# A change to a kernel

A Trainium2 kernel in raw Bass. Each change is traced through the code before it is run; then its result is given, and at the end why.

## The inputs

From the reference program:

~~~python
D_MODEL = 1024
BATCH = 1
SEQ = 128
DEPTH = 1
DEC_BATCH = 1
DEC_SEQ = 512
PAST_LEN = 128
GRID_W = 64
ROPE_BASE = 10000.0
RET_HEADS = 4
RET_DK = 128
RET_DV = 256
RET_CHUNK = 128
DIFF_HEADS = 8
DIFF_DH = 64
Q_BLOCK = 128
FFN_HIDDEN = -(-8 * D_MODEL // (3 * 256)) * 256
RET_QK_W = RET_HEADS * RET_DK
RET_V_W = RET_HEADS * RET_DV
DIFF_QK_W = DIFF_HEADS * 2 * DIFF_DH
DIFF_V_W = DIFF_HEADS * 2 * DIFF_DH
W_IN_COLS = 2 * RET_QK_W + 2 * RET_V_W + 2 * DIFF_QK_W + DIFF_V_W + 2 * D_MODEL
RMS_EPS = 1e-6
GN_EPS = 1e-5
kernel_name = "hybrid_retention_diffattn_dit_step"
~~~

The reference program's inputs, by name, type and shape:

~~~text
x_prompt: float32 [1, 128, 1024]
x_sample: float32 [1, 512, 1024]
state_ret_fwd: float32 [1, 1, 4, 128, 256]
state_ret_bwd: float32 [1, 1, 4, 128, 256]
cache_diff_k: float32 [1, 1, 128, 8, 2, 64]
cache_diff_v: float32 [1, 1, 128, 8, 128]
c: float32 [1, 1024]
c_ctx: float32 [1024]
norm1_g: float32 [1, 1024]
norm2_g: float32 [1, 1024]
w_ada: float32 [1, 1024, 6144]
b_ada: float32 [1, 6144]
w_in: float32 [1, 1024, 8192]
b_gate: float32 [1, 2048]
ret_decay_fwd: float32 [1, 4]
ret_decay_bwd: float32 [1, 4]
ret_gn_g: float32 [1, 1024]
w_ret_out: float32 [1, 1024, 1024]
diff_lambda_q1: float32 [1, 64]
diff_lambda_k1: float32 [1, 64]
diff_lambda_q2: float32 [1, 64]
diff_lambda_k2: float32 [1, 64]
diff_subln_g: float32 [1, 128]
w_diff_out: float32 [1, 1024, 1024]
w_o: float32 [1, 1024, 1024]
w_ffn_gate: float32 [1, 1024, 2816]
w_ffn_up: float32 [1, 1024, 2816]
w_ffn_down: float32 [1, 2816, 1024]
final_norm_g: float32 [1024]
~~~

## The kernel

This version passes the check below. Parts that the changes do not touch are left out, as marked.

~~~python
from contextlib import ExitStack
import numpy as np
import concourse.bass as bass
from concourse import mybir
F32 = mybir.dt.float32
F32R = mybir.dt.float32r
ACT = mybir.ActivationFunctionType
ALU = mybir.AluOpType
AX = mybir.AxisListType
P = 128
D = 1024
KT = D // P
LAT_TILES = 4
TILES = 5
LAT = LAT_TILES * P
TOK = TILES * P
HALF = TOK // 2
UC = 256
BANK = 512
RH = 4
RDV = 256
DH = 8
DHD = 64
# ... lines 24 to 31 left out
PHASES = [("qk_r", 4, "act", "act"), ("v_r", 4, "act", "act"), ("g_r", 4, "act", "act"),
          ("gate_r", 4, "act", "act"), ("gate_d", 4, "act", "act"), ("ret_out", 4, "dve", "dve"),
          ("q_d", 4, "act", "act"), ("k_d", 4, "act", "act"), ("v_d", 4, "act", "act"),
# ... lines 35 to 37 left out
def lay_out_phases():
    first, count, reader, before, start = {}, {}, {}, {}, {}
    unit, total = 0, {"act": 2, "dve": 2}
    last = [("act", 2), ("dve", 2)]
    for name, n, *readers in PHASES:
        first[name], count[name], reader[name] = unit, n, readers
        before[name] = list(last)
        start[name] = dict(total)
        same = readers[0] == readers[1]
        for s in range(2):
            last[s] = (readers[s], total[readers[s]] + (2 * n - 2 + 2 * s if same else n))
        for e in set(readers):
            total[e] += 2 * n if same else n
        unit += n
    return first, count, reader, before, start
FIRST, COUNT, READER, BEFORE, START = lay_out_phases()
ADA_FIRST = {"gate_r": 0, "gate_d": 4, "ret_out": 8, "v_d": 12}
AHEAD = 1
# ... lines 56 to 63 stand in the diff
    if r[0] == r[1]:
        return i * 4 + (START[name][r[0]] + 2 * par + j + 1)
    return i * 2 + (START[name][r[par]] + j + 1)
def unit_of(name, i, par):
# ... lines 68 to 75 stand in the diff
        ctx.enter_context(nc.sbuf_tensor("arena", [P, arena_bytes // 4], F32))
        origin = nc.sbuf_base - arena_bytes
        def at(name, kb, shape, dt=F32):
            return nc.alloc_sbuf_tensor_at(name, shape, dt, offset=origin + int(kb * KB))
        def small(name, shape, dt=F32):
            return ctx.enter_context(nc.sbuf_tensor(name, shape, dt))
        def sem(name):
            return ctx.enter_context(nc.semaphore(name))
        H, W, A, B, Y, M, S = 0, 40, 88, 128, 148, 168, 188
        h_hi = at("h_hi", H, [P, KT, TOK], F32R)
        h_lo = at("h_lo", H + 20, [P, KT, TOK], F32R)
        mod_rows = at("mod_rows", H + 24, [2, 2 * D])
# ... lines 88 to 94 stand in the diff
        mix_lo = at("mix_lo", H + 20, [P, KT, TOK], F32R)
        h2_hi = at("h2_hi", H, [P, KT, TOK], F32R)
        h2_lo = at("h2_lo", H + 20, [P, KT, TOK], F32R)
        w_raw = [at(f"w_raw{s}", W + 8 * s, [P, KT, UC]) for s in range(2)]
        w_hi = [at(f"w_hi{s}", W + 16 + 8 * s, [P, KT, UC], F32R) for s in range(2)]
        w_lo = [at(f"w_lo{s}", W + 32 + 8 * s, [P, KT, UC], F32R) for s in range(2)]
        x_nat = at("x_nat", A, [P, TILES, D])
# ... lines 102 to 106 left out
        lam_in = at("lam_in", A + 31, [P, 4, DHD])
        lam_mul = at("lam_mul", A + 32, [P, 2, DHD])
        qk_r = at("qk_r", A, [P, 2 * RH, TOK])
        v_r = at("v_r", A + 20, [P, TILES, D])
        yg_hi = at("yg_hi", A, [P, KT, TOK], F32R)
        yg_lo = at("yg_lo", A + 20, [P, KT, TOK], F32R)
        qk_d = at("qk_d", A, [P, 2 * DH, TOK])
        od_hi = at("od_hi", A, [P, KT, TOK], F32R)
        od_lo = at("od_lo", A + 20, [P, KT, TOK], F32R)
        hid_hi = at("hid_hi", A, [P, KT, TOK], F32R)
        hid_lo = at("hid_lo", A + 20, [P, KT, TOK], F32R)
        rope = at("rope", B, [P, 2, LAT])
        swapped = at("swapped", B + 4, [P, 2, LAT])
        rope_tmp = at("rope_tmp", B + 8, [P, 2, LAT])
        g_r = at("g_r", B, [P, TILES, D])
        v_d = at("v_d", B, [P, TILES, D])
        gate_row = at("gate_row", B, [P, 4, D])
        fin_g = at("fin_g", B + 16, [P, D])
        ada_a = [at(f"ada_a{s}", Y + 8 * s if s < 5 else H + 8 * (s - 5), [P, KT, UC]) for s in range(8)]
        y_nat = at("y_nat", Y, [P, TILES, D])
        gate_d = at("gate_d", Y, [P, KT, TOK])
        x1 = at("x1", Y, [P, TILES, D])
        k_fb = at("k_fb", M, [P, 2, TILES, P])
        q_fb = at("q_fb", M + 5, [P, 2, LAT_TILES, P])
        state = at("state", M + 9, [P, 2, LAT_TILES, RDV])
        s_ends = at("s_ends", M + 17, [P, 2, RDV])
        mixT = at("mixT", M, [P, KT, TOK])
        diag_r = at("diag_r", M, [P, TILES, P])
        silu_g = at("silu_g", M, [P, 2, TOK])
        hid_f = at("hid_f", M + 5, [P, 2, TOK])
        gated = at("gated", M + 10, [P, 4, UC])
        junk2 = at("junk2", M + 16, [P, D])
        kc_T = at("kc_T", S, [P, DH, P])
        decay = at("decay", S + 4, [P, RH, P])
        w_q = at("w_q", S + 6, [P, 2, RH, P])
        v_cache = at("v_cache", S + 4, [P, D])
        hf = at("hf", S + 10, [P, 3, TOK])
        ada_b = [at(f"ada_b{s}", S + 4 + 4 * s, [P, KT // 2, UC]) for s in range(2)]
        ada_acc = at("ada_acc", S + 12, [P, 2, 2, UC])
        k_head = at("k_head", S + 10, [P, TOK])
# ... lines 147 to 149 left out
        junk_o = at("junk_o", S + 8, [P, P])
        aT = at("aT", S + 10, [P, 3, TILES, P])
        ident = small("ident", [P, P])
        cols = small("cols", [P, ROWS])
        mod = small("mod", [P, 48, 2])
        silu_c = small("silu_c", [P, KT, 2])
        sc = small("sc", [P, KT, 2])
        stats = small("stats", [P, 40])
        rstd = small("rstd", [P, 40])
        pos_col = small("pos_col", [P, 2])
        w_k = small("w_k", [P, 2, RH])
# ... lines 161 to 167 stand in the diff
        ones_col = small("ones_col", [P, 1])
        mean_var = stats[:, :].rearrange("p (n c) -> p n c", c=2)
# ... lines 170 to 175 stand in the diff
            return x.rearrange("p (b c) -> p b c", b=2)
        def one_tile(x, n):
            return x[:, bass.ds(n, 1), :].rearrange("p a (b c) -> p (a b) c", b=2)
        w_landed = [sem(f"w_landed{s}") for s in range(2)]
        w_hi_done, w_lo_done = sem("w_hi_done"), sem("w_lo_done")
        mm_done = sem("mm_done")
        freed = {"act": sem("freed_act"), "dve": sem("freed_dve")}
        ld_ident, ld_rows, ld_x, ld_kc = sem("ld_ident"), sem("ld_rows"), sem("ld_x"), sem("ld_kc")
        ld_tab, ld_rope, ld_scal, ld_vc = sem("ld_tab"), sem("ld_rope"), sem("ld_scal"), sem("ld_vc")
        ld_x1, ld_fin = sem("ld_x1"), sem("ld_fin")
        ada_a_in = [sem(f"ada_a_in{s}") for s in range(8)]
        ada_b_in = [sem(f"ada_b_in{s}") for s in range(2)]
        r_ctx_out, vd_stored, k_stored, stored = sem("r_ctx_out"), sem("vd_stored"), sem("k_stored"), sem("stored")
        rows_T = sem("rows_T")
        cols_ready = sem("cols_ready")
        kc_ps, kc_done = sem("kc_ps"), sem("kc_done")
        setup_a, setup_v = sem("setup_a"), sem("setup_v")
        dve_step = sem("dve_step")
        sub_ready = sem("sub_ready")
        ada_row_ps, ada_row, ada_cols = sem("ada_row_ps"), sem("ada_row"), sem("ada_cols")
        ada_pre = sem("ada_pre")
        ada_step = sem("ada_step")
        norm = {n: {q: sem(f"{n}_{q}") for q in ("sums", "mean", "root", "scaled")}
                for n in ("norm1", "normy", "normo", "norm2", "normf")}
        n2t = {n: {q: sem(f"{n}_{q}") for q in ("ps", "f", "f2", "hi", "lo", "scale")} for n in ("h", "yg", "od", "h2")}
        rope_in, rope_mul = sem("rope_in"), sem("rope_mul")
        rope_done = sem("rope_done")
        r_k, r_kT, r_kfb, r_s, r_dec = sem("r_k"), sem("r_kT"), sem("r_kfb"), sem("r_s"), sem("r_dec")
        r_q, r_s0, r_kv, r_ends, r_state = sem("r_q"), sem("r_s0"), sem("r_kv"), sem("r_ends"), sem("r_state")
# ... lines 205 to 213 stand in the diff
        hid_h, hid_l = sem("hid_h"), sem("hid_l")
        y_done = sem("y_done")
        def act_split(act, unit, s):
            act.wait_ge(w_landed[s], (unit - s) * 8 + 16)
            act.wait_ge(mm_done, unit * 2 - 2 + AHEAD)
            act.activation(w_hi[s][:, :, :], w_raw[s][:, :, :], ACT.Copy).then_inc(w_hi_done, 1)
        def dve_split(dve, unit, s):
# ... lines 221 to 223 left out
        def pe_wait_unit(pe, name, i, par):
            r, val = BEFORE[name][par]
            pe.wait_ge(freed[r], val)
# ... lines 227 to 229 left out
        def sums_over_partitions(pe, slot, out):
            for m in range(2):
                for c in range(2):
                    last = pe.matmul(out[:, 2 * m + c:2 * m + c + 1], ada_acc[:, slot, c, m * P:(m + 1) * P],
                                     ones_col[:, :], start=True, stop=True)
            return last
        def pe_ada_sums(pe, name, i, par):
            pe.wait_ge(ada_step, i * 32 + (16 * (ADA_FIRST[name] + par) + 32))
            return sums_over_partitions(pe, par, bank(4 * par + 3, 4, HALF))
        def pe_T_unit(pe, name, i, par, hi, lo, split=None):
            for j in range(2):
                cs = slice(j * P, (j + 1) * P)
                for k in range(KT):
                    if split and par == 0 and j == 0:
                        pe.wait_ge(split[0], split[1] + k + 1)
                    for n, (w, x) in enumerate(((w_lo[par], hi), (w_hi[par], lo), (w_hi[par], hi))):
                        for h in range(2):
                            last = pe.matmul(bank(4 * par + 2 * j + h, HALF), w[:, k, cs],
# ... lines 248 to 252 left out
        def pe_N_unit(pe, name, i, par, hi, lo, kt=KT, split=None):
            for t in range(TILES):
                ts = slice(t * P, (t + 1) * P)
# ... lines 256 to 270 left out
        def pe_to_T(pe, which, src, diagonals=None):
# ... lines 272 to 290 left out
        def act_to_T_shifted(act, which, hi, shift):
            q = n2t[which]
            def modulate(k):
# ... lines 294 to 296 left out
                out, x, scale, bias = modulated(which, shift, k, 1, slice(LAT, TOK))
                act.activation(out, x, ACT.Identity, scale=scale, bias=bias).then_inc(q["f"], 1)
            act.wait_ge(q["scale"], 1)
            modulate(0)
            for k in range(KT):
# ... lines 302 to 305 left out
                act.activation(hi[:, k, :], hf[:, k % 3, :], ACT.Copy).then_inc(q["hi"], 1)
        def dve_to_T_shifted(dve, which, hi, lo, shift):
            q = n2t[which]
            dve.wait_ge(q["scale"], 1)
            for k in range(KT + 2):
                if k < KT:
# ... lines 312 to 314 left out
                    out, x, scale, bias = modulated(which, shift, k, 0, slice(0, LAT))
                    dve.tensor_scalar(out, x, scale, bias, ALU.mult, ALU.add).then_inc(q["f2"], 1)
# ... lines 317 to 320 left out
        def act_to_T(act, which, hi, scale):
            q = n2t[which]
            for k in range(KT):
                act.wait_ge(q["ps"], k + 1)
                act.activation(hi[:, k, :], in_pair(k), ACT.Copy, scale=scale(k)).then_inc(q["hi"], 1)
        def dve_to_T(dve, which, hi, lo, scale):
            q = n2t[which]
            for k in range(KT):
                dve.wait_ge(q["hi"], k + 1)
                dve.scalar_tensor_tensor(lo[:, k, :], in_pair(k), scale(k), hi[:, k, :].bitcast(F32),
                                         ALU.mult, ALU.subtract).then_inc(q["lo"], 1)
# ... lines 332 to 344 left out
        def _(sp):
# ... lines 346 to 348 left out
            sp.dma_start(x_nat[:, 0:LAT_TILES, :], a["x_sample"][0].rearrange("(t p) c -> p t c", p=P)).then_inc(ld_x, 16)
            sp.dma_start(x_nat[:, LAT_TILES, :], a["x_prompt"][0]).then_inc(ld_x, 16)
# ... lines 351 to 392 left out
            sp.wait_ge(k_stored, 16)
            sp.wait_ge(r_ctx_out, RH * 32)
        @block.gpsimd
        def _(pool):
            pool.dma_start(ident[:, :], a["const_ident"]).then_inc(ld_ident, 16)
# ... lines 398 to 412 left out
            def swap_halves(name, qk, size, first, tile0, i, par):
                pool.wait_ge(freed["act"], freed_after(name, i, par, 1))
                pool.wait_ge(rope_done, i * 2 + (first + par + AHEAD))
                tile = i * 4 + (tile0 + 2 * par)
                for r in range(0, P, size):
                    f = r + size if (r // size) % 2 == 0 else r - size
                    pool.dma_start(swapped[r:r + size, :, :], qk[f:f + size, bass.ds(tile, 2), 0:LAT]).then_inc(rope_in, 16)
            with pool.Fori(0, 2) as i:
# ... lines 421 to 424 left out
            def load_ends(h):
                for n, src in enumerate(("state_ret_fwd", "state_ret_bwd")):
                    pool.dma_start(s_ends[:, n, :], a[src][0, 0, bass.ds(h, 1)].rearrange("h k v -> k (h v)")).then_inc(r_s0, 16)
            def weigh_queries(h):
                q = qk_r[:, bass.ds(h, 1), 0:LAT].rearrange("p a (c i) -> p (a c) i", i=P)
                for n in range(2):
                    w = w_q[:, n, bass.ds(h, 1), :].to_broadcast([P, LAT_TILES, P])
                    pool.tensor_tensor(q_fb[:, n, :, :], q, w, ALU.mult).then_inc(r_q, 1)
            def place_ends():
                for n, c in enumerate((0, LAT_TILES - 1)):
# ... lines 435 to 439 left out
            with pool.Fori(0, RH - 1) as h:
# ... lines 441 to 448 left out
            for name in ("gate_r", "gate_d", "ret_out"):
                with pool.Fori(0, 2) as i:
# ... lines 451 to 454 left out
            load_ada("v_d", 0, 0)
            for name, first, tile0 in (("q_d", 4, 0), ("k_d", 8, DH)):
                with pool.Fori(0, 2) as i:
                    for par in range(2):
                        swap_halves(name, qk_d, P // 4, first, tile0, i, par)
            for i, par in ((0, 1), (1, 0), (1, 1)):
                load_ada("v_d", i, par)
            pool.wait_ge(ada_step, 16 * 17)
# ... lines 463 to 483 stand in the diff
                pool.tensor_tensor(diag[:, n, :, :], ident[:, :].unsqueeze(1).to_broadcast([P, 4, P]),
                                  mod[:, m:m + 4, (n // 2) % 2:(n // 2) % 2 + 1].to_broadcast([P, 4, P]), ALU.mult).then_inc(gb_diag, 1)
            pool.wait_ge(mix_sum, KT)
            pool.dma_start(x1[:, 0:LAT_TILES, :], a["x_sample"][0].rearrange("(t p) c -> p t c", p=P)).then_inc(ld_x1, 16)
            pool.dma_start(x1[:, LAT_TILES, :], a["x_prompt"][0]).then_inc(ld_x1, 16)
            pool.dma_start(fin_g[:, :], a["final_norm_g"].partition_broadcast(P)).then_inc(ld_fin, 16)
        @block.tensor
        def _(pe):
            pe.wait_ge(ld_ident, 16)
            pe.wait_ge(ld_rows, 8 * 16)
            pe.transpose(bank(6, ROWS), rows[0:ROWS, :], ident[0:ROWS, 0:ROWS]).then_inc(rows_T, 1)
            pe.wait_ge(ld_kc, 16)
            for h in range(DH):
                last = pe.transpose(bank(4 + h // 4, P, (h % 4) * P), k_cache[:, h * P:(h + 1) * P], ident[:, :])
# ... lines 498 to 500 left out
            def mod_columns(group, start, stop):
                pe.wait_ge(ada_row, group)
                for m in range(start, stop):
                    last = pe.transpose(bank(7, 2, 2 * m), mod_rows[0:2, m * P:(m + 1) * P], ident[0:2, 0:2])
                last.then_inc(ada_cols, 1)
            pe.wait_ge(freed["act"], 2)
            for n in range(6):
                if n == 5:
                    mod_columns(1, 0, 8)
                    pe.wait_ge(ada_pre, 32)
                    for m in range(2):
                        sums_over_partitions(pe, m, bank(7, 4, 2 * (12 + 2 * m)))
                pe.wait_ge(ada_a_in[n], 16)
                for k in range(KT):
                    last = pe.matmul(psum[0:2, n * UC:(n + 1) * UC], silu_c[:, k, :], ada_a[n][:, k, :],
# ... lines 516 to 536 left out
            def states_and_outputs(h, next_too):
# ... lines 538 to 540 left out
                for s in range(4):
# ... lines 542 to 544 left out
                    pe.matmul(bank(4 + s % 2, RDV), k_fb[:, 0, f, :], v_chunk(f), start=True, stop=True)
                    pe.matmul(bank(4 + s % 2, RDV, RDV), k_fb[:, 1, b, :], v_chunk(b), start=True, stop=True).then_inc(r_kv, 1)
# ... lines 547 to 550 left out
                for p_, c in enumerate(OUT_ORDER):
                    pe.wait_ge(r_y, h * TILES + (AHEAD + max(0, p_ - 1)))
                    out = bank(6 + p_ % 2, RDV)
                    if c < LAT_TILES:
                        pe.wait_ge(r_state, h * 3 + (2 if c in (1, 2) else 3))
                        if c in (0, LAT_TILES - 1):
# ... lines 557 to 559 left out
                    pe.matmul(out, s_dec[:, c, :], v_chunk(c), start=(c == LAT_TILES), stop=True).then_inc(r_out, 1)
# ... lines 561 to 563 left out
            with pe.Fori(0, RH - 1) as h:
# ... lines 565 to 575 left out
            pe_dense(pe, "q_d", pe_T_unit, h_hi, h_lo)
            pe_dense(pe, "k_d", pe_T_unit, h_hi, h_lo)
            pe_dense(pe, "v_d", pe_N_unit, h_hi, h_lo)
            pe.wait_ge(freed["act"], START["diff_out"]["act"])
            pe.wait_ge(rope_done, 12 + AHEAD)
            for h in range(DH):
                last = pe.transpose(bank(6 + h // 4, P, (h % 4) * P), qk_d[:, DH + h, LAT:TOK], ident[:, :])
# ... lines 583 to 645 stand in the diff
                pe.matmul(bank(n), ones[:, :], diag[:, n, :, :].rearrange("p a b -> p (a b)"),
                          start=True, stop=True).then_inc(gb_ps, 1)
            pe.wait_ge(norm["normo"]["scaled"], TILES)
            pe.wait_ge(gb_row, 8)
            pe_to_T(pe, "od", o_nat)
            pe_dense(pe, "diff_out", pe_T_unit, od_hi, od_lo, split=(n2t["od"]["lo"], 0))
            pe_dense(pe, "w_o", pe_N_unit, mix_hi, mix_lo, split=(mix_l, 0))
# ... lines 653 to 662 left out
        def _(act):
            load_rows(act, packed[4:])
            primes = iter(range(16))
            def set_table(func, **kw):
                n = next(primes)
                return act.activation(prime[:, n:n + 1], ident[:, 0:1], func, **kw)
            act.wait_ge(rows_T, 1)
            act.activation(cols[:, :], bank(6, ROWS), ACT.Copy).then_inc(cols_ready, 1)
            for n, row in enumerate((ROW_C, ROW_CCTX)):
                act.activation(silu_c[:, :, n], bank(6, KT, row), ACT.Silu).then_inc(freed["act"], 1)
            def sums(which, src, waste):
                for t in range(TILES):
                    if t:
                        act.wait_ge(norm[which]["sums"], t)
                    act.activation(waste[:, :], src[:, t, :], ACT.Square, accum_out=stats[:, t:t + 1]).then_inc(norm[which]["sums"], 1)
            def block_sums(which, done0):
                def evacuate(i, par):
                    for t in range(TILES):
                        if t in (0, LAT_TILES):
                            act.wait_ge(x1_done, i * 4 + (done0 + 2 * par + (1 if t == 0 else 2) + AHEAD))
                        act.wait_ge(norm[which]["sums"], i * (2 * TILES) + (par * TILES + t + AHEAD))
                        act.activation(junk2[:, 0:UC], x1[:, t, bass.ds(i * (2 * UC) + par * UC, UC)], ACT.Square,
                                       accum_out=stats[:, bass.ds(i * 2 + (t * 4 + par), 1)]).then_inc(norm[which]["sums"], 1)
# ... lines 686 to 693 left out
            act.activation(kc_T[:, :, :].rearrange("p a b -> p (a b)"), psum[:, 4 * BANK:6 * BANK], ACT.Copy).then_inc(kc_done, 1)
            act.wait_ge(setup_v, 1)
            act.activation(w_k[:, :, :], gam_c[:, :, :], ACT.Exp, scale=-1.0).then_inc(setup_a, 1)
            act.wait_ge(setup_v, 2)
            act.activation(stats[:, 8:16], gam_c[:, :, :].rearrange("p a b -> p (a b)"), ACT.Ln).then_inc(setup_a, 1)
            act.wait_ge(setup_v, 4)
            act.activation(lamv[:, 0:2], lamv[:, 0:2], ACT.Exp).then_inc(setup_a, 1)
            act.activation(gam_c[:, :, :], lg[:, :, :], ACT.Exp, scale=float(P)).then_inc(setup_a, 1)
            act.wait_ge(setup_v, 6)
            act.activation(w_k[:, :, :], w_k[:, :, :], ACT.Exp).then_inc(setup_a, 1)
            act.activation(decay[:, :, :], decay[:, :, :], ACT.Exp).then_inc(setup_a, 1)
            for n in range(2):
                for h in range(RH):
                    act.activation(w_q[:, n, h, :], row_pos[:, n, :], ACT.Exp, scale=lg[:, n, h:h + 1]).then_inc(setup_a, 1)
            def evacuate_rows(u, v):
                act.wait_ge(ada_row_ps, v)
                act.activation(mod_rows[:, u * UC:v * UC], psum[0:2, u * UC:v * UC], ACT.Copy).then_inc(ada_row, 1)
            evacuate_rows(0, 4)
            act.wait_ge(w_landed[0], 16)
            act.activation(w_hi[0][:, :, :], w_raw[0][:, :, :], ACT.Copy).then_inc(w_hi_done, 1)
# ... lines 714 to 729 left out
            def copy_T(name, dst, tile0, scale):
                def evacuate(i, par):
                    for j in range(2):
                        act.wait_ge(mm_done, ready(name, i, par, j))
                        act.activation(one_tile(dst, i * 4 + (tile0 + 2 * par + j)), T_tile(4 * par + 2 * j), ACT.Copy,
                                       scale=scale).then_inc(freed["act"], 1)
                return evacuate
            def copy_N(name, dst, func, after=0):
                def evacuate(i, par):
# ... lines 739 to 748 left out
                    act.activation(dst[:, LAT_TILES, bass.ds(cs, UC)], bank(4 * par + 2, UC), func).then_inc(freed["act"], 1)
# ... lines 750 to 754 left out
            def copy_keys(h):
                act.activation(k_head[:, :], qk_r[:, bass.ds(h + RH, 1), :].rearrange("p a i -> p (a i)"), ACT.Copy).then_inc(r_k, 1)
            def weigh_keys(h):
                act.wait_ge(r_kT, h + 1)
                for n in range(2):
                    act.activation(k_fb[:, n, :, :].rearrange("p a b -> p (a b)"), psum[:, 0:TOK], ACT.Copy,
                                   scale=w_k[:, n, bass.ds(h, 1)]).then_inc(r_kfb, 1)
            def store_and_evacuate(h, next_too):
# ... lines 763 to 766 left out
                act.activation(kv_ctx[:, :], bank(5), ACT.Copy).then_inc(r_ctx, 1)
# ... lines 768 to 773 left out
                for p_, c in enumerate(OUT_ORDER):
                    act.wait_ge(r_out, h * TILES + (p_ + 1))
                    act.activation(y_nat[:, c, bass.ds(h * RDV, RDV)], bank(6 + p_ % 2, RDV), ACT.Copy).then_inc(r_y, 1)
                act.wait_ge(r_ctx_out, h * 32 + 32)
            set_table(ACT.Copy).then_inc(r_y, AHEAD)
# ... lines 779 to 781 left out
            with act.Fori(0, RH - 1) as h:
# ... lines 783 to 786 left out
            def normalize_head(h):
                for t in range(TILES):
                    n, y = h * TILES + t, y_nat[:, t, bass.ds(h * RDV, RDV)]
                    act.activation(y, y, ACT.Identity, scale=rstd[:, bass.ds(n, 1)],
                                   bias=rstd[:, bass.ds(n + RH * TILES, 1)]).then_inc(y_norm, 1)
            def gate(name, dst, col0):
                def evacuate(i, par):
                    if name == "gate_r":
                        normalize_head(i * 2 + par)
                    for j in range(2):
# ... lines 797 to 800 left out
                        act.activation(one_tile(dst, tile), T_tile(4 * par + 2 * j), ACT.Sigmoid,
                                       bias=cols[:, bass.ds(tile + (ROW_BGATE + col0), 1)]).then_inc(freed["act"], 1)
                return evacuate
            set_table(ACT.Sigmoid)
            dense("gate_r", gate("gate_r", mixT, 0))
            act_to_T(act, "yg", yg_hi, gn_gain)
            dense("gate_d", gate("gate_d", gate_d, KT))
            dense("ret_out", lambda i, par: None)
            dense("q_d", copy_T("q_d", qk_d, 0, DHD ** -0.5))
            dense("k_d", copy_T("k_d", qk_d, DH, 1.0))
# ... lines 811 to 865 stand in the diff
                act.wait_ge(gb_ps, n + 1)
                act.activation(gate_row[:, n // 2, (n % 2) * BANK:(n % 2 + 1) * BANK], bank(n), ACT.Copy).then_inc(gb_row, 1)
            act.wait_ge(sub_ready, 1)
            act_to_T(act, "od", od_hi, subln_gain)
            def mix_hi_part(i, par):
                for j in range(2):
                    act.wait_ge(mix_sum, i * 4 + (2 * par + j + 1))
                    tile = i * 4 + (2 * par + j)
                    act.activation(one_tile(mix_hi, tile), one_tile(mixT, tile), ACT.Copy).then_inc(mix_h, 1)
            dense("diff_out", mix_hi_part)
            set_table(ACT.Copy).then_inc(norm["norm2"]["sums"], AHEAD)
# ... lines 877 to 880 left out
            def up(third):
                name = f"up{third}"
                def evacuate(i, par):
                    for j in range(2):
# ... lines 885 to 888 left out
                        else:
                            act.wait_ge(freed["dve"], freed_after(name, i, 1, j))
                            tile = i * 2 + j
                            act.activation(hid_hi[:, bass.ds(tile, 1), :].rearrange("p a b -> p (a b)"),
                                           hid_f[:, j, :], ACT.Copy).then_inc(hid_h, 1)
                return evacuate
            set_table(ACT.Silu)
            for third in range(3):
                dense(f"up{third}", up(third))
                if third == 2:
                    set_table(ACT.Copy).then_inc(norm["normf"]["sums"], AHEAD)
# ... lines 900 to 902 left out
        def _(dve):
# ... lines 904 to 921 left out
            def mean(which, n, scale, eps, first=0):
                dve.tensor_scalar(rstd[:, 0:n], stats[:, first:first + n], scale, eps, ALU.mult, ALU.add).then_inc(norm[which]["mean"], 1)
# ... lines 924 to 937 left out
            for t in range(TILES):
                dve.tensor_scalar(x_nat[:, t, :], x_nat[:, t, :], rstd[:, t:t + 1], None, ALU.mult).then_inc(norm["norm1"]["scaled"], 1)
            y, u, t0, t1, log1p = flat(w_k), flat(gam_c), stats[:, 16:24], stats[:, 24:32], stats[:, 8:16]
            dve.wait_ge(setup_a, 1)
            dve.tensor_scalar(u, y, 1.0, None, ALU.add).then_inc(setup_v, 1)
# ... lines 943 to 966 left out
            dve.tensor_scalar(w_k[:, :, :], w_k[:, :, :], P ** -0.5, None, ALU.mult).then_inc(setup_v, 1)
            dve.tensor_scalar(decay[:, :, :], decay[:, :, :], P ** -0.5, None, ALU.mult).then_inc(setup_v, 1)
# ... lines 969 to 981 left out
            dve.tensor_scalar(sub_gain[:, :], cols[:, ROW_SUBLN:ROW_SUBLN + 1], 1.0 - LAM_INIT, None, ALU.mult).then_inc(sub_ready, 1)
            def scales(which, m, gain):
                dve.wait_ge(dve_step, steps[0])
                (dve.scalar_tensor_tensor(sc[:, :, :], mod[:, m:m + KT, :], 1.0,
                                              cols[:, gain:gain + KT].unsqueeze(2).to_broadcast([P, KT, 2]), ALU.add, ALU.mult)
                 .then_inc(n2t[which]["scale"], 1))
# ... lines 988 to 1011 left out
            def rotate(name, qk, first, tile0, swaps, before):
                def evacuate(i, par):
                    x = qk[:, bass.ds(i * 4 + (tile0 + 2 * par), 2), 0:LAT]
                    dve.wait_ge(freed["act"], freed_after(name, i, par, 1))
                    dve.wait_ge(rope_done, i * 2 + (first + par + AHEAD))
                    dve.tensor_tensor(rope_tmp[:, :, :], x, rope[:, 0:1, :].to_broadcast([P, 2, LAT]), ALU.mult).then_inc(rope_mul, 1)
                    dve.wait_ge(rope_in, i * (32 * swaps) + (before + 16 * swaps * (par + 1)))
                    dve.tensor_tensor(swapped[:, :, :], swapped[:, :, :], rope[:, 1:2, :].to_broadcast([P, 2, LAT]), ALU.mult).then_inc(rope_mul, 1)
                    dve.wait_ge(rope_mul, i * 4 + (2 * (first + par) + 2))
                    dve.tensor_tensor(x, rope_tmp[:, :, :], swapped[:, :, :], ALU.add).then_inc(rope_done, 1)
# ... lines 1022 to 1027 left out
            with dve.Fori(0, RH) as h:
                dve.wait_ge(r_s0, h * 32 + 32)
                for s in range(3):
# ... lines 1031 to 1033 left out
                    for n, (c_to, c_from) in enumerate(((s + 1, s), (2 - s, 3 - s))):
                        last = dve.scalar_tensor_tensor(state[:, n, c_to, :], state[:, n, c_from, :] if s else s_ends[:, n, :],
                                                        gam_c[:, n, bass.ds(h, 1)], bank(4 + s % 2, RDV, n * RDV), ALU.mult, ALU.add)
                    last.then_inc(r_state, 1)
                    if s == 1:
                        dve.wait_ge(r_s, h + 1)
                        dve.tensor_tensor(s_dec[:, :, :], psum[:, 2 * BANK:2 * BANK + TOK].rearrange("p (c i) -> p c i", i=P),
                                          decay[:, bass.ds(h, 1), :].to_broadcast([P, TILES, P]), ALU.mult).then_inc(r_dec, 1)
# ... lines 1042 to 1051 left out
            dve.tensor_scalar(rstd[:, 0:n], mean_var[:, :, 1], GN_EPS, None, ALU.add).then_inc(norm["normy"]["mean"], 1)
            inverse("normy", n)
            dve.scalar_tensor_tensor(rstd[:, n:2 * n], mean_var[:, :, 0], -1.0, rstd[:, 0:n], ALU.mult, ALU.mult).then_inc(norm["normy"]["scaled"], 1)
            def gate_head(i, par):
                hs = bass.ds((i * 2 + par) * RDV, RDV)
                dve.wait_ge(y_norm, (i * 2 + par) * TILES + TILES)
                dve.tensor_tensor(y_nat[:, :, hs], y_nat[:, :, hs], g_r[:, :, hs], ALU.mult).then_inc(y_gated, 1)
# ... lines 1059 to 1062 left out
            def gated_ret(i, par):
                for j in range(2):
                    dve.wait_ge(mm_done, ready("ret_out", i, par, j))
                    if j == 1:
                        dve.tensor_copy(mod[:, bass.ds(i * 4 + (GATE1 + 2 * (ADA_FIRST["ret_out"] + par)), 2), :],
                                        bank(4 * par + 3, 4, HALF).rearrange("p (m s) -> p m s", s=2))
                    x = one_tile(mixT, i * 4 + (2 * par + j))
                    dve.tensor_tensor(x, T_tile(4 * par + 2 * j), x, ALU.mult).then_inc(freed["dve"], 1)
            dense("ret_out", gated_ret)
            ada_partial("v_d", 0, 0)
            dve.wait_ge(ld_rope, 32)
            dense("q_d", rotate("q_d", qk_d, 4, 0, 4, 128))
            dense("k_d", rotate("k_d", qk_d, 8, DH, 4, 128 + 256))
            dense("v_d", nothing, peel=1)
            dve.wait_ge(freed["act"], START["diff_out"]["act"])
            dve.wait_ge(freed["dve"], START["diff_out"]["dve"])
# ... lines 1079 to 1126 stand in the diff
            for t in range(TILES):
                x = o_nat[:, t, :].rearrange("p (h e) -> p h e", e=P)
                dve.tensor_tensor(x, x, r[:, :, t:t + 1].to_broadcast([P, DH, P]), ALU.mult).then_inc(norm["normo"]["scaled"], 1)
            dve_to_T(dve, "od", od_hi, od_lo, subln_gain)
            def mixed(i, par):
                for j in range(2):
                    tile = i * 4 + (2 * par + j)
                    g, x = one_tile(gate_d, tile), one_tile(mixT, tile)
                    dve.wait_ge(mm_done, ready("diff_out", i, par, j))
                    dve.tensor_tensor(g, T_tile(4 * par + 2 * j), g, ALU.mult).then_inc(freed["dve"], 1)
                    dve.wait_ge(freed["dve"], freed_after("diff_out", i, par, j))
                    dve.tensor_tensor(x, x, g, ALU.add).then_inc(mix_sum, 1)
# ... lines 1139 to 1144 left out
            def residual(name, g, done0):
                def evacuate(i, par):
                    cs = bass.ds(i * (2 * UC) + par * UC, UC)
                    for j in range(2):
                        dve.wait_ge(mm_done, ready(name, i, par, j))
                        nt = LAT_TILES if j == 0 else 1
                        src = bank(4 * par + 2 * j, nt * UC).rearrange("p (t c) -> p t c", c=UC) if j else \
                            psum[:, 4 * par * BANK:(4 * par + 2) * BANK].rearrange("p (t c) -> p t c", c=UC)
                        row = gate_row[:, 2 * g + j:2 * g + j + 1, cs].to_broadcast([P, nt, UC])
                        x = x1[:, 0:LAT_TILES, cs] if j == 0 else x1[:, LAT_TILES:TILES, cs]
                        dve.wait_ge(x1_done, i * 4 + (done0 + 2 * par + j + AHEAD))
                        dve.tensor_tensor(gated[:, 0:nt, :], src, row, ALU.mult).then_inc(freed["dve"], 1)
                        dve.wait_ge(freed["dve"], freed_after(name, i, par, j))
                        dve.tensor_tensor(x, x, gated[:, 0:nt, :], ALU.add).then_inc(x1_done, 1)
# ... lines 1159 to 1162 left out
            mean("norm2", TILES, 1.0 / D, RMS_EPS, first=20)
            inverse("norm2", TILES)
            for t in range(TILES):
                dve.tensor_scalar(diag_r[:, t, :], ident[:, :], rstd[:, t:t + 1], None, ALU.mult).then_inc(norm["norm2"]["scaled"], 1)
            dve_to_T_shifted(dve, "h2", h2_hi, h2_lo, SHIFT2)
            def hidden(third):
                name = f"up{third}"
                base = sum(COUNT[f"up{n}"] for n in range(third))
                def evacuate(i, par):
                    if par == 0:
                        return
                    for j in range(2):
# ... lines 1175 to 1177 left out
                        dve.tensor_tensor(in_halves(hid_f[:, j, :]), T_tile(4 + 2 * j), in_halves(silu_g[:, j, :]),
                                          ALU.mult).then_inc(freed["dve"], 1)
# ... lines 1180 to 1193 left out
            for t in range(TILES):
                dve.scalar_tensor_tensor(x1[:, t, :], x1[:, t, :], rstd[:, t:t + 1], fin_g[:, :], ALU.mult, ALU.mult).then_inc(y_done, 1)
# ... lines 1196 to 1228 left out
~~~

## The check

Each version is built for the chip and then run in the instruction-level simulator with its race detector on. The run must end, and the outputs must be finite and agree with the reference within bounds. A version can fail by a data race, a semaphore race, a deadlock, NaN or inf, wrong values, a read of memory that it has not written, or a refusal by the build. The simulator fills memory that was never written with NaN and refuses most reads of bytes that still belong to an earlier tile.

## Change 1, to the kernel above

~~~diff
--- before.py
+++ after.py
@@ -56,8 +56,7 @@
 SETUP_ACT, SETUP_DVE = 14, 8
 SHIFT1, SCALE1, GATE1, SHIFT2, SCALE2, GATE2 = (KT * n for n in range(6))
 SHIFTED = ("h", "h2")
-PBUF = (0, 1, 2, 0, 1)
-TBUF = (0, 1, 0, 1, 2)
+QT = DH * TILES
 OUT_ORDER = (4, 1, 2, 0, 3)
 def freed_after(name, i, par, j):
     r = READER[name]
@@ -68,8 +67,8 @@
     return i * 2 + (FIRST[name] + par)
 def ready(name, i, par, j):
     return i * 4 + (2 * FIRST[name] + 2 * par + j + 1 + AHEAD)
-def tile_of(h, t):
-    return h + t // TILES, t % TILES, h * TILES + t
+def keys_of(n):
+    return TOK if n % TILES < LAT_TILES else P
 def build(nc, a, o):
     with ExitStack() as ctx:
         arena_bytes = 205 * KB + 512
@@ -88,7 +87,6 @@
         o_nat = at("o_nat", H, [P, TILES, D])
         k_out = at("k_out", H + 16, [P, D])
         probs = at("probs", H + 20, [P, 3, 2, TOK])
-        qz = at("qz", H + 35, [P, TILES, 2, P])
         diag = at("diag", H + 20, [P, 8, 4, P])
         ones = at("ones", H + 36, [P, P])
         mix_hi = at("mix_hi", H, [P, KT, TOK], F32R)
@@ -161,7 +159,7 @@
         lg = small("lg", [P, 2, RH])
         gam_c = small("gam_c", [P, 2, RH])
         lamv = small("lamv", [P, 3])
-        sm = small("sm", [P, TILES, 7])
+        sm = small("sm", [P, 8, 7])
         prime = small("prime", [P, 16])
         sub_gain = small("sub_gain", [P, 1])
         spare = small("spare", [P, 3])
@@ -170,6 +168,9 @@
         psum = ctx.enter_context(nc.psum_tensor("psum", [P, 8 * BANK], F32))
         def bank(b, n=BANK, at_=0):
             return psum[:, b * BANK + at_:b * BANK + at_ + n]
+        def scores_at(n, m):
+            first = 3 * (n % 2) * BANK + m * (896 if n % TILES < LAT_TILES else 2 * BANK)
+            return psum[:, first:first + keys_of(n)]
         def T_tile(b):
             return psum[:, b * BANK:(b + 2) * BANK].rearrange("p (b c) -> p b c", b=2)[:, :, 0:HALF]
         def in_halves(x):
@@ -205,9 +206,10 @@
         r_ctx, r_out, r_y, r_bn, r_mv = sem("r_ctx"), sem("r_out"), sem("r_y"), sem("r_bn"), sem("r_mv")
         y_norm, y_gated = sem("y_norm"), sem("y_gated")
         k_ps = sem("k_ps")
-        at_z, at_qz, at_s, at_max, at_e = sem("at_z"), sem("at_qz"), sem("at_s"), sem("at_max"), sem("at_e")
-        at_r, at_f, at_a, at_T, at_aT, at_o = (sem(n) for n in ("at_r", "at_f", "at_a", "at_T", "at_aT", "at_o"))
-        at_oe = sem("at_oe")
+        k_copied = sem("k_copied")
+        at_s, at_max, at_e = sem("at_s"), sem("at_max"), sem("at_e")
+        at_r, at_f, at_w, at_a, at_T, at_aT, at_o = (sem(n) for n in ("at_r", "at_f", "at_w", "at_a", "at_T", "at_aT", "at_o"))
+        at_oc, at_oe = sem("at_oc"), sem("at_oe")
         ones_set, gb_diag, gb_ps, gb_row = sem("ones_set"), sem("gb_diag"), sem("gb_ps"), sem("gb_row")
         mix_sum, mix_h, mix_l = sem("mix_sum"), sem("mix_h"), sem("mix_l")
         x1_done = sem("x1_done")
@@ -463,21 +465,16 @@
             pool.dma_start(v_cache[:, :], a["cache_diff_v"][0, 0].rearrange("p h e -> p (h e)")).then_inc(ld_vc, 16)
             pool.wait_ge(freed["act"], START["diff_out"]["act"])
             pool.dma_start(o["new_diff_v"][0, 0].rearrange("p h e -> p (h e)"), v_d[:, LAT_TILES, :]).then_inc(vd_stored, 16)
-            pool.memset(qz[:, :, :, :], 0.0).then_inc(at_z, 1)
-            pool.wait_ge(at_z, 1)
-            def fill_qz(t, src):
-                for m in range(2):
-                    r = slice(m * DHD, (m + 1) * DHD)
-                    pool.tensor_copy(qz[r, t, m, :], src(r)).then_inc(at_qz, 1)
-            for t in range(TILES):
-                fill_qz(t, lambda r: qk_d[r, 0, t * P:(t + 1) * P])
-            pool.wait_ge(at_oe, 2)
+            pool.wait_ge(k_copied, 1)
             pool.dma_start(o["new_diff_k"][0, 0].rearrange("p h m d -> p (h m d)"), k_out[:, :]).then_inc(k_stored, 16)
-            with pool.Fori(1, DH) as h:
-                for t in range(TILES):
-                    pool.wait_ge(at_s, h * (2 * TILES) + (2 * t + 2 - 2 * TILES))
-                    fill_qz(t, lambda r: qk_d[r, bass.ds(h, 1), t * P:(t + 1) * P])
-            pool.wait_ge(at_T, DH * TILES)
+            for n in range(QT):
+                size = keys_of(n)
+                p0, p1 = probs[:, n % 3, 0, 0:size], probs[:, n % 3, 1, 0:size]
+                pool.wait_ge(at_f, n + 1)
+                pool.tensor_scalar(p1, p1, sm[:, n % 8, 6:7], None, ALU.mult).then_inc(at_w, 1)
+                pool.wait_ge(at_w, n + 1)
+                pool.tensor_tensor(p0, p0, p1, ALU.add).then_inc(at_a, 1)
+            pool.wait_ge(at_T, QT)
             pool.memset(ones[:, :], 1.0).then_inc(ones_set, 1)
             for n in range(8):
                 m = (GATE1 if n < 4 else GATE2) + 4 * (n % 2)
@@ -583,63 +580,53 @@
             last.then_inc(k_ps, 1)
             pe.wait_ge(ld_vc, 16)
             pe.wait_ge(kc_done, 1)
-            def scores(h0, t0, m, first=False):
-                h, t, n = tile_of(h0, t0)
-                pe.wait_ge(at_qz, n * 2 + (m + 1))
-                if not first:
-                    pe.wait_ge(at_e, n * 2 + (m - 1))
+            def scores(n):
+                h, t = n // TILES, n % TILES
+                b0 = 3 * (n % 2)
+                if n >= 2:
+                    pe.wait_ge(at_e, 2 * n - 2)
+                m0, m1 = slice(0, DHD), slice(DHD, P)
+                q = slice(t * P, (t + 1) * P)
+                k = DH + h
                 if t < LAT_TILES:
-                    k = qk_d[:, bass.ds(h + DH, 1), 0:LAT].rearrange("p a i -> p (a i)")
-                    pe.matmul(bank(2 * m), qz[:, t, m, :], k, start=True, stop=True)
-                    k = kc_T[:, bass.ds(h, 1), :].rearrange("p a i -> p (a i)")
-                    last = pe.matmul(bank(2 * m + 1, P), qz[:, t, m, :], k, start=True, stop=True)
+                    pe.matmul(bank(b0 + 1, P), qk_d[m0, h, q], kc_T[m0, h, :], start=True, stop=True)
+                    pe.matmul(bank(b0 + 2, LAT - P), qk_d[m1, h, q], qk_d[m1, k, P:LAT], start=True, stop=True)
+                    pe.matmul(bank(b0), qk_d[m0, h, q], qk_d[m0, k, 0:LAT], start=True, stop=True)
+                    pe.matmul(bank(b0 + 2, P, LAT - P), qk_d[m1, h, q], kc_T[m1, h, :], start=True, stop=True)
+                    last = pe.matmul(bank(b0 + 1, P, LAT - P), qk_d[m1, h, q], qk_d[m1, k, 0:P], start=True, stop=True)
                 else:
-                    k = qk_d[:, bass.ds(h + DH, 1), LAT:TOK].rearrange("p a i -> p (a i)")
-                    last = pe.matmul(bank(2 * m, P), qz[:, t, m, :], k, start=True, stop=True)
+                    pe.matmul(bank(b0, P), qk_d[m0, h, q], qk_d[m0, k, LAT:TOK], start=True, stop=True)
+                    last = pe.matmul(bank(b0 + 2, P), qk_d[m1, h, q], qk_d[m1, k, LAT:TOK], start=True, stop=True)
                 last.then_inc(at_s, 1)
-            def weights_T(h0, t0, first=False):
-                h, t, n = tile_of(h0, t0)
+            def weights_T(n):
                 pe.wait_ge(at_a, n + 1)
-                if not first:
+                if n >= 1:
                     pe.wait_ge(at_aT, n)
-                for c in range(TILES if t < LAT_TILES else 1):
-                    last = pe.transpose(bank(4 + c // 4, P, (c % 4) * P), probs[:, PBUF[t], 0, c * P:(c + 1) * P], ident[:, :])
+                for c in range(keys_of(n) // P):
+                    if c == LAT_TILES and n >= 1:
+                        pe.wait_ge(at_oe, n)
+                    last = pe.transpose(bank(6 + c // 4, P, (c % 4) * P), probs[:, n % 3, 0, c * P:(c + 1) * P], ident[:, :])
                 last.then_inc(at_T, 1)
-            def outputs(h0, t0):
-                h, t, n = tile_of(h0, t0)
+            def outputs(n):
+                h, t = n // TILES, n % TILES
                 pe.wait_ge(at_aT, n + 1)
-                pe.wait_ge(at_oe, n + (2 if t == 0 else 1))
-                out = bank(6 + t % 2, P)
-                for c in range(TILES if t < LAT_TILES else 1):
-                    if t == LAT_TILES:
-                        val = v_d[:, LAT_TILES, bass.ds(h * P, P)]
-                    else:
-                        val = v_d[:, c, bass.ds(h * P, P)] if c < LAT_TILES else v_cache[:, bass.ds(h * P, P)]
-                    last = pe.matmul(out, aT[:, TBUF[t], c, :], val, start=(c == 0),
-                                     stop=(c == LAT_TILES or t == LAT_TILES))
+                if n >= 1:
+                    pe.wait_ge(at_oe, n)
+                hs = slice(h * P, (h + 1) * P)
+                chunks = keys_of(n) // P
+                for c in range(chunks):
+                    val = v_d[:, LAT_TILES, hs] if t == LAT_TILES else v_d[:, c, hs] if c < LAT_TILES else v_cache[:, hs]
+                    last = pe.matmul(bank(7, P, 2 * P), aT[:, n % 3, c, :], val, start=(c == 0), stop=(c == chunks - 1))
                 last.then_inc(at_o, 1)
-            scores(0, 0, 0, first=True)
-            scores(0, 0, 1, first=True)
-            scores(0, 1, 0)
-            scores(0, 1, 1)
-            scores(0, 2, 0)
-            weights_T(0, 0, first=True)
-            scores(0, 2, 1)
-            with pe.Fori(0, DH - 1) as h:
-                for t in range(2, TILES + 2):
-                    scores(h, t + 1, 0)
-                    weights_T(h, t - 1)
-                    scores(h, t + 1, 1)
-                    outputs(h, t - 2)
-            for t in range(2, TILES + 2):
-                if t + 1 < TILES:
-                    scores(DH - 1, t + 1, 0)
-                if t - 1 < TILES:
-                    weights_T(DH - 1, t - 1)
-                if t + 1 < TILES:
-                    scores(DH - 1, t + 1, 1)
-                outputs(DH - 1, t - 2)
-            pe.wait_ge(at_oe, 2 + DH * TILES)
+            pe.wait_ge(k_copied, 1)
+            for slot in range(-1, QT + 4):
+                if 0 <= slot - 4:
+                    outputs(slot - 4)
+                if 0 <= slot - 3 < QT:
+                    weights_T(slot - 3)
+                if slot + 1 < QT:
+                    scores(slot + 1)
+            pe.wait_ge(at_oe, QT)
             pe.wait_ge(ones_set, 1)
             for n in range(8):
                 pe.wait_ge(gb_diag, n + 1)
@@ -811,55 +798,30 @@
             dense("v_d", copy_N("v_d", v_d, ACT.Copy, after=12))
             act.wait_ge(r_ctx_out, RH * 32)
             act.wait_ge(k_ps, 1)
-            act.activation(k_out[:, :], psum[:, 6 * BANK:8 * BANK], ACT.Copy).then_inc(at_oe, 2)
-            def exp(h0, t0, m):
-                h, t, n = tile_of(h0, t0)
-                size = TOK if t < LAT_TILES else P
-                if m == 0 and not (isinstance(h0, int) and h0 == 0 and t0 < 3):
-                    pe_read = n - (1 if t < 2 else 2)
-                    act.wait_ge(at_T, pe_read)
-                act.wait_ge(at_max, n * 2 + (m + 1))
-                act.activation(probs[:, PBUF[t], m, 0:size], psum[:, 2 * m * BANK:2 * m * BANK + size], ACT.Exp,
-                               bias=sm[:, t, m:m + 1], accum_out=sm[:, t, 2 + m:3 + m]).then_inc(at_e, 1)
-            def evacuate_T(h0, t0):
-                h, t, n = tile_of(h0, t0)
-                size = TOK if t < LAT_TILES else P
+            act.activation(k_out[:, :], psum[:, 6 * BANK:8 * BANK], ACT.Copy).then_inc(k_copied, 1)
+            def exp(n):
+                if n >= 3:
+                    act.wait_ge(at_T, n - 2)
+                act.wait_ge(at_max, n + 1)
+                size = keys_of(n)
+                for m in range(2):
+                    act.activation(probs[:, n % 3, m, 0:size], scores_at(n, m), ACT.Exp, bias=sm[:, n % 8, m:m + 1],
+                                   accum_out=sm[:, n % 8, 2 + m:3 + m]).then_inc(at_e, 1)
+            def evacuate_T(n):
+                size = keys_of(n)
                 act.wait_ge(at_T, n + 1)
-                act.activation(aT[:, TBUF[t], :, :].rearrange("p a b -> p (a b)")[:, 0:size],
-                               psum[:, 4 * BANK:4 * BANK + size], ACT.Copy).then_inc(at_aT, 1)
-            def evacuate_o(h0, t0):
-                h, t, n = tile_of(h0, t0)
-                act.wait_ge(at_o, n + 1)
-                if t == LAT_TILES:
-                    act.wait_ge(k_stored, 16)
-                act.wait_ge(at_oe, n + 2)
-                act.activation(junk_o[:, :], bank(6 + t % 2, P), ACT.Square, scale=sm[:, t, 4:5],
-                               accum_out=stats[:, bass.ds(n, 1)])
-                act.activation(o_nat[:, t, bass.ds(h * P, P)], bank(6 + t % 2, P), ACT.Copy, scale=sm[:, t, 4:5]).then_inc(at_oe, 1)
+                if n >= 3:
+                    act.wait_ge(at_o, n - 2)
+                act.activation(aT[:, n % 3, :, :].rearrange("p a b -> p (a b)")[:, 0:size],
+                               psum[:, 6 * BANK:6 * BANK + size], ACT.Copy).then_inc(at_aT, 1)
             set_table(ACT.Exp)
-            exp(0, 0, 0)
-            exp(0, 0, 1)
-            exp(0, 1, 0)
-            exp(0, 1, 1)
-            exp(0, 2, 0)
-            evacuate_T(0, 0)
-            exp(0, 2, 1)
-            with act.Fori(0, DH - 1) as h:
-                for t in range(2, TILES + 2):
-                    exp(h, t + 1, 0)
-                    evacuate_T(h, t - 1)
-                    exp(h, t + 1, 1)
-                    evacuate_o(h, t - 2)
-            for t in range(2, TILES + 2):
-                if t == TILES - 1:
+            for slot in range(QT + 3):
+                if slot >= 3:
+                    evacuate_T(slot - 3)
+                if slot < QT:
+                    exp(slot)
+                if slot == QT:
                     set_table(ACT.Sqrt)
-                if t + 1 < TILES:
-                    exp(DH - 1, t + 1, 0)
-                if t - 1 < TILES:
-                    evacuate_T(DH - 1, t - 1)
-                if t + 1 < TILES:
-                    exp(DH - 1, t + 1, 1)
-                evacuate_o(DH - 1, t - 2)
             root("normo", DH * TILES)
             act.wait_ge(vd_stored, 16)
             for n in range(8):
@@ -1079,48 +1041,35 @@
             link(dve.tensor_tensor(mod[:, GATE1:, :], mod[:, GATE1:, :],
                                    cols[:, ROW_BADA + GATE1:ROW_BADA + 48].unsqueeze(2).to_broadcast([P, 32, 2]), ALU.add))
             scales("h2", SCALE2, ROW_G2)
-            def maximum(h0, t0, m):
-                h, t, n = tile_of(h0, t0)
-                size = TOK if t < LAT_TILES else P
-                dve.wait_ge(at_s, n * 2 + (m + 1))
-                dve.reduce_max(sm[:, t, m:m + 1], psum[:, 2 * m * BANK:2 * m * BANK + size], axis=AX.X,
-                               negate=True).then_inc(at_max, 1)
-            def weights(h0, t0, part):
-                h, t, n = tile_of(h0, t0)
-                size = TOK if t < LAT_TILES else P
-                p0, p1 = probs[:, PBUF[t], 0, 0:size], probs[:, PBUF[t], 1, 0:size]
-                if part == 0:
-                    dve.wait_ge(at_e, n * 2 + 2)
-                    dve.reciprocal(sm[:, t, 4:6], sm[:, t, 2:4]).then_inc(at_r, 1)
-                    dve.wait_ge(at_r, n + 1)
-                    dve.tensor_scalar(sm[:, t, 6:7], sm[:, t, 5:6], sm[:, t, 2:3], lamv[:, 2:3], ALU.mult, ALU.mult).then_inc(at_f, 1)
-                else:
-                    dve.wait_ge(at_f, n + 1)
-                    dve.scalar_tensor_tensor(p0, p1, sm[:, t, 6:7], p0, ALU.mult, ALU.add).then_inc(at_a, 1)
-            maximum(0, 0, 0)
-            maximum(0, 0, 1)
-            maximum(0, 1, 0)
-            weights(0, 0, 0)
-            maximum(0, 1, 1)
-            weights(0, 0, 1)
-            maximum(0, 2, 0)
-            weights(0, 1, 0)
-            maximum(0, 2, 1)
-            weights(0, 1, 1)
-            with dve.Fori(0, DH - 1) as h:
-                for t in range(2, TILES + 2):
-                    maximum(h, t + 1, 0)
-                    weights(h, t, 0)
-                    maximum(h, t + 1, 1)
-                    weights(h, t, 1)
-            for t in range(2, TILES):
-                if t + 1 < TILES:
-                    maximum(DH - 1, t + 1, 0)
-                weights(DH - 1, t, 0)
-                if t + 1 < TILES:
-                    maximum(DH - 1, t + 1, 1)
-                weights(DH - 1, t, 1)
-            dve.wait_ge(at_oe, 2 + DH * TILES)
+            def maximum(n):
+                dve.wait_ge(at_s, n + 1)
+                at_, apart = 3 * (n % 2) * BANK, (896 if n % TILES < LAT_TILES else 2 * BANK)
+                both = psum[:, at_:at_ + 2 * apart].rearrange("p (m k) -> p m k", m=2)[:, :, 0:keys_of(n)]
+                dve.reduce_max(sm[:, n % 8, 0:2], both, axis=AX.X, negate=True).then_inc(at_max, 1)
+            def factor(n):
+                v = sm[:, n % 8, :]
+                dve.wait_ge(at_e, 2 * n + 2)
+                dve.reciprocal(v[:, 4:6], v[:, 2:4]).then_inc(at_r, 1)
+                dve.wait_ge(at_r, n + 1)
+                dve.tensor_scalar(v[:, 6:7], v[:, 5:6], v[:, 2:3], lamv[:, 2:3], ALU.mult, ALU.mult).then_inc(at_f, 1)
+            def evacuate_o(n):
+                h, t = n // TILES, n % TILES
+                x, r0, out = bank(7, P, 2 * P), sm[:, n % 8, 4:5], o_nat[:, t, h * P:(h + 1) * P]
+                if t == LAT_TILES:
+                    dve.wait_ge(k_stored, 16)
+                dve.wait_ge(at_o, n + 1)
+                dve.tensor_scalar(out, x, r0, None, ALU.mult).then_inc(at_oc, 1)
+                dve.wait_ge(at_oc, n + 1)
+                dve.scalar_tensor_tensor(junk_o[:, :], x, r0, out, ALU.mult, ALU.mult,
+                                         accum_out=stats[:, n:n + 1]).then_inc(at_oe, 1)
+            for slot in range(-1, QT + 4):
+                if 0 <= slot - 4:
+                    evacuate_o(slot - 4)
+                if 0 <= slot - 1 < QT:
+                    factor(slot - 1)
+                if slot + 1 < QT:
+                    maximum(slot + 1)
+            dve.wait_ge(at_oe, QT)
             mean("normo", DH * TILES, 1.0 / P, RMS_EPS)
             inverse("normo", DH * TILES)
             r = rstd[:, :].rearrange("p (h t) -> p h t", t=TILES)
~~~

### Trace

1. Hunks in order.
- Constants: PBUF and TBUF go; `QT` = 40.
- `tile_of` is replaced by `keys_of(n)`, which gives 640 or 128.
- `qz` is removed; `sm` grows to [P, 8, 7].
- `scores_at`: banks 0-2 for even n, 3-5 for odd n.
- Semaphores: `at_z` and `at_qz` go; `k_copied`, `at_w` and `at_oc` are new.
- Pool: the qz fill goes; Pool scales and adds `probs`.
- PE: K=64 score matmuls on partitions 0-63 (m0) and 64-127 (m1), transposes into banks 6-7, outputs into `bank(7, P, 256)`.
- ACT: `exp` and `evacuate_T` are unrolled; `evacuate_o` leaves ACT.
- DVE: one `reduce_max` for both maps, `factor`, `evacuate_o`.

2. Score layout for latent n, relative to b0*512. Map 0 is columns 0-639 and map 1 is 896-1535.
- Matmul 1 (m0) writes 512-639, the cache keys.
- Matmul 2 (m1) writes 1024-1407, keys 128-511.
- Matmul 3 (m0) writes 0-511.
- Matmul 4 (m1) writes 1408-1535, the cache keys.
- Matmul 5 (m1) writes 896-1023, keys 0-127.

Both maps hold keys 0-511 and then the cache, matching `v_d[:, c]` followed by `v_cache`. The context tile writes 0-127 and 1024-1151, and `scores_at` uses 2*BANK. The `reduce_max` view for odd context n spans 1536-3584, inside 4096, sliced to 128 columns per map. Every column read is written by a `start=True, stop=True` matmul, and clearing bits leaves data intact. The values are laid out correctly.

3. Row tiles in `scores`. Operands sliced at `m0` start at partition 0 and those at `m1` at partition 64, each with K=64. The Trainium skill, TensorE: Matmul & The Clock Gate, says the row tile position follows the operands' start partition and that matmuls in distinct row groups run concurrently. So this change introduces two row tiles. The removed code used the zero-padded `qz` with K=128, a single row tile.
- Bank b0+1 is written by `pe.matmul(bank(b0 + 1, P), qk_d[m0, h, q], kc_T[m0, h, :], ...)` from row tile 0.
- The same bank is written by `pe.matmul(bank(b0 + 1, P, LAT - P), qk_d[m1, h, q], qk_d[m1, k, 0:P], ...)` from row tile 64.
- Both write all 128 partitions, so all four quadrants are shared.

Does anything order them? No wait lies between matmul 1 and matmul 5, and only matmul 5 carries an increment. The Trainium skill, PSUM — Partial Sum Buffer, states that different row tiles may not access one bank at the same time and that software must synchronise them, and its rule is to guard PSUM by bank × quadrant, not by address. The same page says matmuls start and complete in program order, but that does not make one finish before a later one in another row tile starts. The three matmuls in between give distance in time, not a completion signal. This pair exists already at n = 0 (bank 1), directly after `pe.wait_ge(k_copied, 1)`, and at every latent tile. It is an unordered bank conflict on every schedule.

4. Score banks against their readers. `scores(n)` waits `at_e >= 2n-2`, which is both exps of tile n-2, the last user of those banks: n=2 waits for 2, n=39 for 76. `exp(n-2)` waited `at_max >= n-1`, so DVE's read is finished too. `exp(n)` waits `at_max >= n+1`, so ACT and DVE never read one set together. For n = 0 and 1, `freed["act"] >= START["diff_out"]["act"]` precedes them. These waits close.

5. Banks 6-7. The first transposes follow `k_copied`, which ends ACT's read of the k transposes. Chunk 4 goes to bank 7 columns 0-127 and the output goes to columns 256-383 of the same bank.
- `outputs(n)` waits `at_aT >= n+1` (ACT has read tile n) and `at_oe >= n` (DVE has read output n-1).
- `weights_T(n+1)` at c == 4 waits `at_oe >= n+1`.
- `evacuate_T(n+1)` waits `at_T >= n+2`. For a latent tile this follows that `at_oe` wait. For a context tile it reads 128 columns of bank 6 only.
- `evacuate_o(n)` waits `at_o >= n+1`, after `at_aT >= n+1`.

The three engines take turns on bank 7. `start=(c == 0)` opens each output group, and no transpose falls inside one.

6. The `probs` ring of 3.
- `exp(n)` waits `at_T >= n-2`, so the transposes of tile n-3 are done, and these followed `at_a >= n-2`.
- Pool waits `at_f >= n+1`, which follows `at_e >= 2n+2`.
- Between its two instructions Pool waits `at_w >= n+1`.
- All Pool operands are in SBUF, with a [P,1] fp32 scalar.

p0 + p1*f is the same quantity as the removed `scalar_tensor_tensor`.

The `aT` ring: `evacuate_T(n)` waits `at_o >= n-2` for the readers of slot n%3.

7. The `sm` ring of 8.
- `maximum(n+8)` overwrites columns 0:2. It follows `at_s >= n+9`, and so `at_e >= 2n+14`, well past `exp(n)`.
- `exp(n+8)` rewrites 2:4 after `at_T >= n+6`, hence `at_f` past n.
- `factor(n+8)` (slot n+9) rewrites column 4, last read by `evacuate_o(n)`. It waits `at_e >= 2n+18`, after `at_T >= n+6`. `weights_T(n+5)` came after `outputs(n+4)`, which waited `at_oe >= n+4`.
- Column 6 is covered by `at_a` along the same chain.

Eight slots suffice.

8. `evacuate_o`.
- Each instruction has one PSUM tensor input.
- The read of `out` waits `at_oc`.
- x*r0*out is the square of the output, and its accumulated sum matches the old Square.
- `o_nat[:, 4]` at H+16 KB aliases `k_out` and waits `k_stored >= 16`.
- `junk_o` is rewritten each tile. `evacuate_o(n+1)` waits `at_o >= n+2`, and `outputs(n+1)` waited `at_oe >= n+1`, so the writes are ordered.

9. Progress by slot s.
- PE needs `at_aT >= s-3` (ACT slot s-1), `at_oe >= s-4` (DVE slot s-1) and `at_a >= s-2` (factor(s-3), DVE slot s-2). It then needs `at_oe >= s-3`, the first item of DVE slot s, which needs `outputs(s-4)`, already issued, and on a context tile `k_stored`. Last it needs `at_e >= 2s` (ACT slot s-1).
- ACT slot s needs `at_T >= s-2` from PE slot s and `at_max >= s+1` from DVE slot s-1.
- DVE `factor(s-1)` needs ACT slot s-1, and `maximum(s+1)` needs the end of PE slot s.

No cycle forms. The last slot is 43, giving `outputs(39)` and `evacuate_o(39)`, and `at_oe` reaches 40 = QT. The store of `k_out` is issued before Pool's loop, so `k_stored` arrives.

10. Tail and removed waits.
- `diag` at H+20 to H+36 overwrites `probs` after Pool's `at_T >= 40`.
- The `gb` matmuls wait `at_oe >= 40`, which follows every PSUM reader.
- `at_qz` went with `qz`. `qk_d` is now read directly, after `rope_done >= 12 + AHEAD` and the `freed["act"]` wait.
- The `root` and `inverse` bodies are left out.
- `sm` grows by 84 bytes per partition.

11. Weighing. Semaphore counts, rings, layout and progress all close, so a deadlock or wrong values are not expected. The one open fault is step 3: row tiles 0 and 64 write bank b0+1 with no wait between them, first at n = 0, before any other new access could fail. The forecast is a PSUM bank conflict reported as a data race.

Verdict before the run: it fails with a data race (chance of passing: 36 in 100).

### Result

The version failed with a data race.

~~~text
PsumBankConflict: PSUM bank conflict (core 0): PE WRITE(psum) and the earlier PE WRITE(psum) both use PSUM bank 1, partitions 0-31, and nothing orders them: the earlier instruction is PE instruction #4098 and engine PE is only synchronized with PE instructions through #4097. PSUM collision: two Tensor Engine matmuls from different row tiles (stationary operands at SBUF partitions 0 and 64, tiling mode 64x128) write the same PSUM bank quadrant (partitions 0-127 and 0-127) without ordering. The PE array runs different row tiles of one tiling mode concurrently; on trn2 this is NRT error 1004 (PSUM_COLLISION) at 4 or more fp32 columns per matmul and silently wrong sums at 1-2 columns.
Prior Instruction I-3770 :  PE Matmult wait:S[k_copied]>=1 out=[dt.float32@psum_set+512:[[4096, 128], [1, 128]]] in=[dt.float32@kc_T_112_set:[[1024, 64], [1, 128]], dt.float32@qk_d_79_set:[[10240, 64], [1, 128]]] start_tensor_calc=True stop_tensor_calc=True tile_size=(64, 128) tile_position=(0, 0) 
Current Instruction I-3774 :  PE Matmult out=[dt.float32@psum_set+896:[[4096, 128], [1, 128]]] in=[dt.float32@qk_d_79_set+660480:[[10240, 64], [1, 128]], dt.float32@qk_d_79_set+655360:[[10240, 64], [1, 128]]] start_tensor_calc=True stop_tensor_calc=True tile_size=(64, 128) tile_position=(64, 0)  update:S[at_s]++1
~~~

## Trying a fix

Step 3 found this fault: bank 1, partitions 0-31, is `bank(b0 + 1, ...)` at n = 0. I-3770 is the `kc_T` matmul from row tile 0, I-3774 the `LAT - P` matmul from row tile 64. A repair can make the later one wait for the earlier one's completion.

~~~diff
--- before.py
+++ after.py
@@ -211,4 +211,5 @@
         at_r, at_f, at_w, at_a, at_T, at_aT, at_o = (sem(n) for n in ("at_r", "at_f", "at_w", "at_a", "at_T", "at_aT", "at_o"))
         at_oc, at_oe = sem("at_oc"), sem("at_oe")
+        at_row = sem("at_row")
         ones_set, gb_diag, gb_ps, gb_row = sem("ones_set"), sem("gb_diag"), sem("gb_ps"), sem("gb_row")
         mix_sum, mix_h, mix_l = sem("mix_sum"), sem("mix_h"), sem("mix_l")
@@ -590,8 +591,9 @@
                 k = DH + h
                 if t < LAT_TILES:
-                    pe.matmul(bank(b0 + 1, P), qk_d[m0, h, q], kc_T[m0, h, :], start=True, stop=True)
+                    pe.matmul(bank(b0 + 1, P), qk_d[m0, h, q], kc_T[m0, h, :], start=True, stop=True).then_inc(at_row, 1)
                     pe.matmul(bank(b0 + 2, LAT - P), qk_d[m1, h, q], qk_d[m1, k, P:LAT], start=True, stop=True)
                     pe.matmul(bank(b0), qk_d[m0, h, q], qk_d[m0, k, 0:LAT], start=True, stop=True)
                     pe.matmul(bank(b0 + 2, P, LAT - P), qk_d[m1, h, q], kc_T[m1, h, :], start=True, stop=True)
+                    pe.wait_ge(at_row, h * LAT_TILES + t + 1)
                     last = pe.matmul(bank(b0 + 1, P, LAT - P), qk_d[m1, h, q], qk_d[m1, k, 0:P], start=True, stop=True)
                 else:
~~~

`at_row` rises once per latent tile, so `h * LAT_TILES + t + 1` counts exactly through the current tile, ending at 32. PE waits only for its own earlier matmul, so no cycle arises, and the next increment follows the wait. Banks b0 and b0+2 each stay with one row tile, and reuse waits on `at_e`. One more semaphore is needed. The remaining risk is a later fault hidden so far, in the `probs`, `sm` or bank 7 turns; a pass is more likely. Chance of passing: 82 in 100.

The patched version passed the check.

The run confirms that ordering the pair in bank b0 + 1 was enough for the check; the patched version was not run on a chip. The patch cures the fault: the fifth matmul waits for the first one's completion at each latent tile. It gives up only overlap between those two, and the K=64 maps and Pool's share of the weights stay. No other printed score bank has two row tiles.

## Why change 1 failed

The rule that decides the case is in the Trainium skill, PSUM — Partial Sum Buffer: two row tiles may not use one bank at the same time, and software must order them. The kernel before the change contracted over all 128 partitions through the zero-padded `qz`, so its score matmuls had one row tile.

A true overlap of matmuls this wide on trn2 gives error 1004. Whether this pair overlaps on a chip, with matmuls of 384, 512 and 128 columns between them, was not tested.

The trace in hindsight. Step 3 decided it, resting on the layout in step 2. Step 4's case n = 0 and 1 leaned on `START["diff_out"]["act"]`, and step 10 noted that the `root` and `inverse` bodies are left out. The trace named no second fault. The patched version differs from the failing one only by `at_row`, so its pass supports, for the simulator, the rings, the sharing of bank 7 and the progress argued in steps 4 to 10.

To carry over. When a change slices matmul operands to K below 128 at different start partitions, list for each PSUM bank which row tiles write it. Where two row tiles of one tiling mode share a bank quadrant, even in disjoint columns, check for a wait that can pass only once the earlier matmul has completed, such as one on its own increment, or an explicit drain, since queue order and matmuls in between do not order them.
